# A change to a kernel

A Trainium2 kernel in raw Bass. Each change is traced through the code before it is run; then its result is given, and at the end why.

## The inputs

From the reference program:

~~~python
D_MODEL = 1024
BATCH = 1
SEQ = 512
DEPTH = 1
HEAD_DIM = 64
GRID_W = 64
NA_HEADS = 8
NA_WIN_ROWS = 8
NA_WIN_COLS = 16
NA_QCOL_BLOCK = 16
NA_KCOL_BLOCK = NA_QCOL_BLOCK + NA_WIN_COLS
DIL_CONFIGS = ((128, 1), (512, 4), (2048, 16))
DIL_HEADS_PER_GROUP = 4
DIL_N_GROUPS = len(DIL_CONFIGS)
DIL_QBLOCK = 64
ROT_DIM = HEAD_DIM // 4
ROPE_THETA = 500000.0
NA_WIDTH = NA_HEADS * HEAD_DIM
DIL_WIDTH = DIL_N_GROUPS * DIL_HEADS_PER_GROUP * HEAD_DIM
DIL_OUT_WIDTH = DIL_HEADS_PER_GROUP * HEAD_DIM
IN_WIDTH = 3 * NA_WIDTH + 3 * DIL_WIDTH + 2 * D_MODEL
PEER_HEADS = 8
PEER_NKEYS = 128
PEER_NEXPERTS = PEER_NKEYS * PEER_NKEYS
PEER_QDIM = 256
PEER_TOPK = 16
PEER_CHUNK = 256
PLE_DIM = 256
RMS_EPS = 1e-6
DEPTH_2 = 2
CHUNK = 64
N_EVEN = (DEPTH_2 + 1) // 2
N_ODD = DEPTH_2 // 2
DIFF_HEADS = 4
DIFF_HEAD_DIM = 64
DIFF_V_DIM = 2 * DIFF_HEAD_DIM
DIFF_WIDTH = DIFF_HEADS * DIFF_V_DIM
Q_BLOCK = 128
POOL_WINDOWS = (2, 4, 8, 16)
POOL_GROUPS = len(POOL_WINDOWS)
def setup_inputs(seed=0):
    out = dict(first_inputs(seed))
    for name, value in second_inputs(seed + 1).items():
        if name != "x":
            out[name + "_2"] = value
    return out
def setup_inputs(seed=0):
    import zlib
    import numpy as np
    out = dict(_drawn_inputs(seed))
    spreads = {}
    factors = {'qk_norm_dil': 2.931,
     'norm_ple': 3.419,
     'norm_final_2': 8.08,
     'ab_lambda_2': 3.387,
     'ab_subln_2': 5.201,
     'gla_b_gk_2': 3.288,
     'gla_norm_2': 27.522,
     'norm_ffn_2': 3.887}
    for name, (base, spread) in spreads.items():
        noise = np.random.default_rng([zlib.crc32(name.encode()), seed]).standard_normal(out[name].shape)
        drawn = base * np.exp(spread * noise) if base else spread * noise
        out[name] = jnp.asarray(drawn.astype(out[name].dtype))
    for name, factor in factors.items():
        out[name] = (out[name] * factor).astype(out[name].dtype)
    return out
~~~

## The kernel

This version passes the check below. Parts that the changes do not touch are left out, as marked.

~~~python
from contextlib import ExitStack
import concourse.bass as bass
from concourse import mybir
import numpy as np
F32 = mybir.dt.float32
F32R = mybir.dt.float32r
U32 = mybir.dt.uint32
I32 = mybir.dt.int32
ACT = mybir.ActivationFunctionType
ALU = mybir.AluOpType
AX = mybir.AxisListType
P = 128
T = 512
D = 1024
DC = D // P
# ... lines 16 to 18 left out
RING = 4
# ... lines 20 to 27 left out
DIL0, DIFF0 = 16, 32
# ... lines 29 to 45 left out
T_PLE = T_V + 128
T_AB = T_PLE + 10
T_ABO = T_AB + 16
# ... lines 49 to 63 left out
H_CAT = 40
# ... lines 65 to 84 left out
M_ID, M_D, M_256, M_128, M_64, M_ROT = range(6)
# ... lines 86 to 94 left out
def cat_chunk(n):
    return n // 2 + 4 * (n % 2)
# ... lines 97 to 151 left out
def program(nc, a, out, gates):
    with ExitStack() as ctx:
        sems = {}
        def S(name):
            if name not in sems:
                sems[name] = ctx.enter_context(nc.semaphore(name))
            return sems[name]
# ... lines 159 to 165 left out
        hS = sb("hS", [P, 2, DC, T], F32R)
        ring_at = nc.sbuf_base
        ring = sb("ring", [P, RING, DC, P])
        rhigh = sb("rhigh", [P, RING, DC, P], F32R)
# ... lines 170 to 177 left out
        pb = ctx.enter_context(nc.psum_tensor("pb", [P, 8, 512], F32))
        rlow = over(ring_at, 0, [P, RING, DC, P], F32R)
        def mat(n):
            return mats[:, n, :]
        def col(c):
            return small[:, c:c + 1]
        class Area:
            def __init__(self, at=0):
                self.at = at
            def take(self, *dims, dt=F32):
                size = int(np.prod(dims))
                if dt is F32R:
                    v = over(arena_at, self.at, [P, *dims], dt)
                    self.at += size
                    return v[tuple(slice(None) for _ in range(len(dims) + 1))]
                v = arena[:, self.at:self.at + size]
                self.at += size
                assert self.at <= ARENA, self.at
                if dt is not F32:
                    v = v.bitcast(dt)
                if len(dims) == 1:
                    return v
                names = "abcd"[:len(dims)]
                left = " ".join(names)
                return v.rearrange(f"p ({left}) -> p {left}", **dict(zip(names[1:], dims[1:])))
# ... lines 203 to 218 left out
        hu = [Area(at).take(DC, T, dt=F32R) for at in (at_blk, at_bias)]
        dil12 = A.take(256)
        at_work = A.at
        ropet = A.take(2, T)
        A.at = at_work
# ... lines 224 to 229 stand in the diff
        mt = B.take(2, 2, T)
        acts = nc.dram_tensor("acts", (NK, P, T), F32, kind="Internal").ap()
        actS = Area().take(2, 2, 8, T, dt=F32R)
        ga = Area(2 * 2 * 8 * T).take(2, T)
# ... lines 234 to 266 left out
        F = Area()
        dq = F.take(4, T)
        dk = F.take(4, T)
        dv = F.take(4, T)
        du = F.take(4, T)
        dot = F.take(4, T)
# ... lines 273 to 279 stand in the diff
        lam = F.take(8)
        lamp = F.take(2, HD)
        G = Area()
        lq = G.take(GH, T)
# ... lines 284 to 309 left out
        def _(sp):
# ... lines 311 to 313 left out
            def tile(n, src):
                if n >= RING:
                    sp.wait_ge(S("tile_done"), n - RING + 1)
                sp.dma_start(ring[:, n % RING, :, :], src).then_inc(S(f"w{n % RING}"), 16)
# ... lines 318 to 336 left out
            sp.wait_ge(S("at_max"), 4)
            sp.dma_start(nabias[:, 0, :, :], a["rpb"][2]).then_inc(S("bias2_in"), 16)
            sp.wait_ge(S("at_max"), 16)
# ... lines 340 to 375 left out
            def out_tile(g, j, r):
                n = T_V + 16 * j + r
                sp.wait_ge(S("tile_done"), g * 16 + (n - RING + 1))
                src = a["ev"][bass.ds(g * 16 + (16 * j + r // 8 * 8), 8), :, r % 8, :]
                sp.dma_start(ring[:, n % RING, :, :], src.rearrange("k p o -> p k o"))\
                    .then_inc(S(f"w{n % RING}"), 16)
# ... lines 382 to 407 left out
            sp.dma_start(poolc, a["c_pool"].partition_broadcast(P)).then_inc(S("pool_in"), 16)
            sp.dma_start(poolw, a["poolw"]).then_inc(S("pool_in"), 16)
            sp.dma_start(diffm, a["c_diff"]).then_inc(S("diff_in"), 16)
            tiles(T_AB + 8, T_AB + 24, W_AB + 8)
# ... lines 412 to 429 left out
        def _(gp):
            def split(s, n, g=0, step=0):
                gp.wait_ge(S("w_high"), g * step + rounded(n))
                gp.tensor_tensor(rlow[:, s, :, :], ring[:, s, :, :], rhigh[:, s, :, :].bitcast(F32),
                                 ALU.subtract).then_inc(S("w_split"), 1)
            def splits(n0, n1):
                turns = (n1 - n0) // RING
                if turns > 1:
                    with gp.Fori(0, turns) as g:
                        for n in range(n0, n0 + RING):
                            split(n % RING, n, g, RING)
                    n0 += turns * RING
                for n in range(n0, n1):
                    split(n % RING, n)
            def keep(n):
                gp.wait_ge(S(f"w{n % RING}"), 16 * (n // RING + 1))
                gp.wait_ge(S("w_split"), n)
                gp.sem_inc(S("w_split"), 1)
            splits(0, T_GATE)
            for o in range(DC):
                splits(T_GATE + 3 * o, T_GATE + 3 * o + 2)
                keep(T_GATE + 3 * o + 2)
            splits(T_OUT, T_QUERY)
            splits(T_QUERY, T_PLE)
# ... lines 454 to 464 stand in the diff
                    d2 = ptmp[:, lvl % 2, :]
                    gp.tensor_copy(d2[:, 0:w], src[:, 0:w])
                    gp.tensor_tensor(d2[:, w:T], src[:, w:T], src[:, 0:T - w], ALU.add).then_inc(S("pool_a"), 1)
                    n += 1
                    gp.wait_ge(S("pool_a"), n)
                    src = d2
                gp.tensor_tensor(src, src, poolc[:, gi, :], ALU.mult).then_inc(S("pool_b"), 1)
# ... lines 472 to 477 stand in the diff
        def _(pe):
            mm = pe.matmul
            def three(dst, a_high, a_low, b_high, b_low, start, stop):
                mm(dst, a_high, b_high, start=start, stop=False)
                mm(dst, a_high, b_low, start=False, stop=False)
                return mm(dst, a_low, b_high, start=False, stop=stop)
            def slot(n):
                pe.wait_ge(S("w_split"), n + 1)
                return n % RING
            def norm(k):
                if k == 3:
                    pe.wait_ge(S("x_upd"), X_PLE)
                for c in range(DC):
                    pe.wait_ge(S("sq_done"), 8 * k + c + 1)
                    mm(pb[:, MS_BANK[k], :], mat(M_D), sq[:, c % 2, :], start=c == 0, stop=c == DC - 1)\
                        .then_inc(S("sq_used"), 1)
            def linear(n, bank, h=hS, hwait=None, chunks=range(DC)):
                w = slot(n)
                for i, c in enumerate(chunks):
                    if hwait is not None:
                        pe.wait_ge(S("h_done"), hwait + i + 1)
                    m = three(pb[:, bank, :], rhigh[:, w, c, :], rlow[:, w, c, :], h[:, 0, c, :], h[:, 1, c, :],
                              i == 0, i == DC - 1)
                m.then_inc(S("tile_done"), 1)
            def by_token(dst, n, tokens, h=(hS[:, 0, :, :], hS[:, 1, :, :])):
                slot(n)
                slot(n + 1)
                s0 = n % RING
                dst = dst.rearrange("p (s o) -> p s o", o=P)
                for c in range(DC):
                    m = three(dst, h[0][:, c, tokens], h[1][:, c, tokens], rhigh[:, s0:s0 + 2, c, :],
                              rlow[:, s0:s0 + 2, c, :], c == 0, c == DC - 1)
# ... lines 510 to 514 left out
            for i in range(22):
                if i < 20:
                    if i >= 3:
                        pe.wait_ge(S("qk_normed"), max(i - 3, 1))
                    linear(T_QKNA + i, QK_BANK[i % 4], hwait=0 if i == 0 else None)
                if 1 <= i <= 20:
# ... lines 521 to 523 left out
                    mm(pb[:, 2 + (i - 1) % 2, :], mat(M_64), sq[:, (i - 1) % 2, :], start=True, stop=True)\
                        .then_inc(S("qk_ms"), 1)
                if i >= 10:
# ... lines 527 to 530 left out
                    mm(pb[:, 4 + r % 2, :], mat(M_ROT), qkd[:, r, :], start=True, stop=True)\
                        .then_inc(S("rope_rot"), 1)
            for k, tile0 in enumerate((T_VD12, T_VD12 + 2, T_VA, T_VA + 2, T_VD0)):
                for t in range(TT):
# ... lines 535 to 539 left out
                        pe.wait_ge(S("v_copied"), n - 1)
                    if k < 2:
                        m = by_token(pb[:, 6 + n % 2, 0:2 * P], tile0, tokens_of(t), hu)
                    else:
                        m = by_token(pb[:, 6 + n % 2, 0:2 * P], tile0, tokens_of(t))
# ... lines 545 to 556 stand in the diff
                    if i >= 2:
                        pe.wait_ge(S("at_pt"), s0 + i - 1)
                        if i >= 4:
                            pe.wait_ge(S("at_out"), s0 + i - 3)
                        outp(i - 2).then_inc(S("at_pv"), 1)
            pe.wait_ge(S("v_copied"), 5 * TT)
            pe.wait_ge(S("rope_done"), 12)
            def na_scores(s):
                j, c = divmod(s, 4)
                for e in range(2):
                    k = qkna[e * HD:(e + 1) * HD, 4 + c, :].rearrange("p (r w) -> p r w", w=GW)
                    m = mm(pb[:, (s % 2) * 2 + e, 0:256].rearrange("p (l k) -> p l k", k=NB_WIN),
                           qkna[e * HD:(e + 1) * HD, c, j * P:(j + 1) * P],
                           k[:, :, NA_START[j]:NA_START[j] + NB_WIN], start=True, stop=True)
                return m
            def na_turn(s):
                if s >= 2:
# ... lines 574 to 580 stand in the diff
                if s == 0:
                    pe.wait_ge(S("va_regrouped"), 16 * 32)
                for e in range(2):
                    for half in range(2):
                        h = 2 * c + e
                        m = mm(pb[e * HD:(e + 1) * HD, 6 + s % 2, 0:P],
# ... lines 587 to 590 left out
            attention(16, 0, na_scores, na_turn, na_out)
            pe.wait_ge(S("at_out"), 16)
            def dil_scores(s):
                u, h = divmod(s, 4)
                e = slice((h % 2) * HD, (h % 2 + 1) * HD)
                c = h // 2
                mm(pb[:, (s % 2) * 2, :], qkd[e, c, u:T:4], qkd[e, 6 + c, :], start=True, stop=True)
                for g in (1, 2):
                    m = mm(pb[:, (s % 2) * 2 + 1, (g - 1) * P:g * P], qkd[e, 2 * g + c, u:T:4],
                           qkd[e, 6 + 2 * g + c, u:T:4], start=True, stop=True)
                return m
            def dil_turn(s):
                if s >= 1:
                    pe.wait_ge(S("at_pt"), DIL0 + s)
                for b in range(6):
                    m = pe.transpose(pb[:, 4 + b // 4, (b % 4) * P:(b % 4 + 1) * P],
                                     sc1[:, s % 2, b * P:(b + 1) * P], mat(M_ID))
                return m
            def dil_out(s):
                u, h = divmod(s, 4)
                dst = pb[(h % 2) * HD:(h % 2 + 1) * HD, 6 + s % 2, 0:P]
                for b in range(6):
# ... lines 613 to 616 left out
                    m = mm(dst, v, pt1[:, s % 2, b * P:(b + 1) * P], start=b == 0, stop=b == 5)
                return m
            attention(16, DIL0, dil_scores, dil_turn, dil_out)
            pe.wait_ge(S("at_out"), DIL0 + 16)
            for o in range(DC):
# ... lines 622 to 624 left out
                linear(T_GATE + 3 * o, b0)
                linear(T_GATE + 3 * o + 1, b0 + 1)
                w = slot(T_GATE + 3 * o + 2)
# ... lines 628 to 631 left out
                m.then_inc(S("tile_done"), 1)
            pe.wait_ge(S("h_raw"), H_MIX + 7)
            for o in range(DC):
                if o >= 4:
                    pe.wait_ge(S("x_upd"), o - 3)
                linear(T_OUT + o, o % 4, h=mS, hwait=H_MIX if o == 0 else None)
# ... lines 638 to 658 left out
            def up(n, e, g=0, step=0):
# ... lines 660 to 665 left out
                m.then_inc(S("tile_done"), 1)
            def down(n, e, x, half, g=0, step=0):
# ... lines 668 to 675 left out
                m.then_inc(S("tile_done"), 1)
# ... lines 677 to 680 left out
            for n in range(3):
                for t in range(TT):
                    src = (choice[:, n, t, :] if n < 2 else
                           score[:, t, :, :].rearrange("p h k -> p (h k)"))
                    m = pe.transpose(pb[:, 4 + n, t * P:(t + 1) * P], src, mat(M_ID))
# ... lines 686 to 689 left out
            for t in range(T):
# ... lines 691 to 695 left out
                mm(pb[:, 4 + (t // 4) % 4, (t % 4) * P:(t % 4 + 1) * P], oh2[:, t // 8 % 2, t % 8, :],
# ... lines 697 to 707 left out
            for half in range(2):
                w = slot(T_PLE + 5 * half)
                if half:
                    pe.wait_ge(S("x_upd"), X_PEER + 4)
                for o in range(4):
                    if half == 0 and o == 3:
                        pe.wait_ge(S("std_done"), 3)
                    for c in range(2):
                        m = mm(pb[:, o, :], ring[:, w, o * 2 + c, :], pT[:, c, :], start=c == 0, stop=c == 1)
                m.then_inc(S("tile_done"), 1)
                for o in range(4):
                    if half == 1:
                        pe.wait_ge(S("e_sig"), o + 1)
                    linear(T_PLE + 5 * half + 1 + o, 4 + o, hwait=H_NORM[2] if half == 0 and o == 0 else None)
            norm(3)
            for i in range(8):
                if i >= 4:
                    pe.wait_ge(S("d_copied"), i - 3)
                linear(T_AB + i, i % 4, hwait=H_NORM[3] if i == 0 else None)
            for n in range(2 * TT):
                if n >= 4:
                    pe.wait_ge(S("d_copied"), 8 + n - 3)
                by_token(pb[:, 4 + n % 4, 0:2 * P], T_AB + 8 + 2 * (n // TT), tokens_of(n % TT))\
                    .then_inc(S("dv_done"), 1)
# ... lines 732 to 741 stand in the diff
                    m = mm(pb[:, (s % 2) * 2 + e, 0:(i + 1) * P], dq[e * HD:(e + 1) * HD, h, i * P:(i + 1) * P],
                           dk[e * HD:(e + 1) * HD, h, 0:(i + 1) * P], start=True, stop=True)
                return m
            def diff_turn(s):
                i, h = divmod(s, 4)
# ... lines 747 to 762 stand in the diff
                    pe.wait_ge(S("h_raw"), H_CAT + 2 * h - 2)
                pe.wait_ge(S("do_sq"), h + 1)
                mm(pb[:, h % 2, :], mat(M_128), sq[:, h % 2, :], start=True, stop=True).then_inc(S("do_ms"), 1)
                pe.wait_ge(S("pooled"), h + 1)
                mm(pb[:, 2 + h % 2, :], poolw[:, h, :], du[:, h, :], start=True, stop=True)\
                    .then_inc(S("pool_mm"), 1)
            for o in range(DC):
                if o >= 4:
                    pe.wait_ge(S("x_upd"), X_PLE + o - 3)
                linear(T_ABO + o, 4 + o % 4, hwait=H_CAT if o == 0 else None,
                       chunks=[cat_chunk(n) for n in range(DC)])
# ... lines 774 to 783 left out
            for i in range(8):
                if i >= 4:
                    pe.wait_ge(S("l_copied"), i - 3)
                linear(T_GLA + i, i % 4, hwait=H_NORM[5] if i == 0 else None)
            pe.wait_ge(S("gkw_split"), 1)
            for c in range(DC):
                m = three(pb[0:16, 4, :], gkwh[:, c, :], gkwl[:, c, :], hS[:, 0, c, :], hS[:, 1, c, :],
                          c == 0, c == DC - 1)
            m.then_inc(S("gk_low"), 1)
            for n in range(4 * TT):
# ... lines 794 to 797 left out
                if n % TT == TT - 1:
                    pe.wait_ge(S("lv_done"), n + 1)
                    pe.sem_inc(S("tile_done"), 2)
            pe.wait_ge(S("gkl_copied"), 1)
            pe.wait_ge(S("l_copied"), 8)
            for h in range(GH):
                m = mm(pb[:, h, :], gku[0:16, h * P:(h + 1) * P], gkl[0:16, :], start=True, stop=True)
# ... lines 805 to 866 left out
            for o in range(DC):
                if o >= 4:
                    pe.wait_ge(S("x_upd"), X_F0 + o - 3)
                linear(T_GLO + o, o % 4, hwait=H_LO if o == 0 else None)
# ... lines 871 to 873 left out
        def _(sc):
            eps = col(C_EPS)
            def high(n, dst, src):
                sc.wait_ge(S("h_raw"), n + 1)
                sc.activation(dst, src, ACT.Copy).then_inc(S("h_high"), 1)
            made = [0]
            def parts(n):
                for m in range(made[0], n + 1):
                    if m not in WHOLE:
                        part(m % RING, 16 * (m // RING + 1))
                made[0] = max(made[0], n + 1)
            def part(s, count):
                sc.wait_ge(S(f"w{s}"), count)
                sc.activation(rhigh[:, s, :, :], ring[:, s, :, :], ACT.Copy).then_inc(S("w_high"), 1)
            def norm(k, x_before):
# ... lines 889 to 901 left out
                if k < 7:
                    parts([0, T_QUERY, T_PLE, T_AB, T_F0, T_GLA, T_F1][k] + 2)
                    for c in range(DC):
                        high(H_NORM[k] + c, hS[:, 0, c, :], sq[:, c % 2, :])
            norm(0, 0)
            for i in range(21):
                if i < 20:
                    parts(T_QKNA + i + 3)
                    sc.wait_ge(S("tile_done"), T_QKNA + i + 1)
# ... lines 911 to 924 left out
                if 2 <= i < 18:
                    e, c = divmod(i - 2, DC)
                    if i == 2:
                        sc.wait_ge(S("h_done"), 8)
                    sc.activation(hu[e][:, c, :].rearrange("p (u m) -> p u m", u=4),
                                  hS[:, e, c, :].bitcast(F32).rearrange("p (m u) -> p u m", u=4), ACT.Copy)\
                        .then_inc(S("h_by_u"), 1)
            for n in range(5 * TT):
                if n % TT == 0:
                    parts(T_VD12 + 2 * (n // TT) + 3)
                sc.wait_ge(S("v_done"), n + 1)
                t, h = n % TT, n // TT % 2 * 2 * P
                dst = (vd12[:, t, h:h + 2 * P] if n < 2 * TT else va[:, t, h:h + 2 * P] if n < 4 * TT
# ... lines 938 to 944 stand in the diff
                        exp(i).then_inc(S("at_exp"), 1)
                    if i >= 1:
                        sc.wait_ge(S("at_turned"), s0 + i)
# ... lines 948 to 956 stand in the diff
            attention(16, 0, na_exp,
                      lambda s: sc.activation(pt1[:, s % 2, 0:512], pb[:, 4 + s % 2, :], ACT.Copy))
            def dil_exp(s):
                v = sc1[:, s % 2, :]
                return sc.activation(v, v, ACT.Exp, bias=st1[:, s % 2, 3:4], accum_out=st1[:, s % 2, 4:5])
            def dil_pt(s):
                src = pb[:, 4:6, :].rearrange("p b n -> p (b n)")[:, 0:768]
                return sc.activation(pt1[:, s % 2, :], src, ACT.Copy)
            attention(16, DIL0, dil_exp, dil_pt)
            for o in range(DC + 1):
                if o < DC:
                    for e in range(2):
                        parts(T_GATE + 3 * o + e + 3)
                        sc.wait_ge(S("tile_done"), T_GATE + 3 * o + e + 1)
# ... lines 971 to 974 left out
                if o >= 1:
                    high(H_MIX + o - 1, mS[:, 0, o - 1, :], sq[:, (o - 1) % 2, :])
            for o in range(DC):
                parts(T_OUT + o + 3)
            norm(1, X_MIX)
            for i in range(PH + 1):
                if i < PH:
                    for half in range(2):
                        parts(T_QUERY + 2 * i + half + 3)
                        sc.wait_ge(S("tile_done"), T_QUERY + 2 * i + half + 1)
                        if i >= 2:
                            sc.wait_ge(S("s_done"), i - 1)
                        sc.activation(qh[:, i % 2, half, :], pb[:, (0, 6)[i % 2] + half, :], ACT.Copy)\
                            .then_inc(S("q_copied"), 1)
                if i >= 1:
# ... lines 990 to 992 left out
                    sc.activation(ssb[:, s, :, :].rearrange("p a b -> p (a b)"),
                                  pb[:, b0:b0 + 2, :].rearrange("p b n -> p (b n)"), ACT.Copy)\
                        .then_inc(S("s_copied"), 1)
            def gelu(k):
                parts(T_U + k + 3)
                sc.wait_ge(S("tile_done"), T_U + k + 1)
# ... lines 999 to 1001 left out
            def act_high(e, half, k, g=0, step=0):
                sc.wait_ge(S("e_raw"), g * step + (e + 1))
                sc.activation(actS[:, half, 0, k, :], std[:, k % 2, :], ACT.Copy).then_inc(S("e_high"), 1)
# ... lines 1005 to 1011 left out
            for n in range(3):
                sc.wait_ge(S("ch_turned"), n + 1)
                sc.activation(chT[:, n, :], pb[:, 4 + n, :], ACT.Copy).then_inc(S("ch_copied"), 1)
            for k in range(U_TOP - 2, U_TOP):
                gelu(k)
            for q in range(T // 4):
# ... lines 1018 to 1023 left out
                sc.activation(gbuf[:, b % 2, :, t0:t0 + 4], src, ACT.Copy).then_inc(S("gb_copied"), 1)
# ... lines 1025 to 1032 left out
            with sc.Fori(0, 7) as g:
                for r in range(16):
                    if r % 8 == 0:
                        sc.wait_ge(S("tile_done"), g * 16 + (T_V + r))
                    act_high(8 + r, (r // 8 + 1) % 2, r % 8, g, 16)
                    m = T_V + r + 3
                    part(m % RING, g * 64 + 16 * (m // RING + 1))
            made[0] = T_V + 115
            for r in range(112, NK):
                if r < 120:
                    if r == 112:
                        sc.wait_ge(S("tile_done"), T_V + r)
                    act_high(8 + r, 1, r % 8)
                parts(T_V + r + 3)
            def hidden(t0, e0, func):
                for i, (kind, j) in enumerate(ffn_tiles()):
                    parts(min(t0 + i + 3, T_END - 1))
# ... lines 1050 to 1052 left out
                    sc.wait_ge(S("tile_done"), t0 + i + 1)
# ... lines 1054 to 1061 left out
            for o in range(DC):
                parts(T_PLE + 4 + o + (o >= 4))
                sc.wait_ge(S("tile_done"), T_PLE + 2 + o + (o >= 4))
# ... lines 1065 to 1068 left out
            for i in range(8):
                parts(T_AB + i + 3)
                sc.wait_ge(S("tile_done"), T_AB + i + 1)
                dst = dq[:, i, :] if i < 4 else dk[:, i - 4, :]
                sc.activation(dst, pb[:, i % 4, :], ACT.Copy, scale=0.125 if i < 4 else 1.0)\
                    .then_inc(S("d_copied"), 1)
            for n in range(2 * TT):
                if n % TT == 0:
                    parts(T_AB + 8 + 2 * (n // TT) + 3)
                sc.wait_ge(S("dv_done"), n + 1)
# ... lines 1079 to 1101 stand in the diff
                    sc.wait_ge(S("do_ms"), h - 1)
                sc.activation(sq[:, h % 2, :], dot[:, h, :], ACT.Square).then_inc(S("do_sq"), 1)
                sc.wait_ge(S("do_ms"), h + 1)
                if h >= 2:
                    sc.wait_ge(S("do_rstd"), h - 1)
# ... lines 1107 to 1113 stand in the diff
                hidden(t0, 128 + 32 * layer, ACT.Relu)
            ffn(4, 0, T_F0, X_AB)
            norm(5, X_F0)
            for i in range(8):
                parts(T_GLA + i + 3)
                sc.wait_ge(S("tile_done"), T_GLA + i + 1)
                dst2 = lq[:, i, :] if i < 4 else lk[:, i - 4, :]
                sc.activation(dst2, pb[:, i % 4, :], ACT.Copy, scale=float(P ** -0.5) if i < 4 else 1.0)\
                    .then_inc(S("l_copied"), 1)
            sc.wait_ge(S("gk_low"), 1)
            sc.activation(gkl[0:16, :], pb[0:16, 4, :], ACT.Copy).then_inc(S("gkl_copied"), 1)
            for n in range(4 * TT):
                if n % TT == 0:
                    parts(T_GLA + 8 + 2 * (n // TT) + 3)
                sc.wait_ge(S("lv_done"), n + 1)
                h = n // TT * 2 * P
                sc.activation(lv[:, n % TT, h:h + 2 * P], pb[:, 6 + n % 2, 0:2 * P], ACT.Copy)\
# ... lines 1131 to 1139 left out
            for i in range(8):
                parts(T_GLA + 16 + i + 3)
                sc.wait_ge(S("tile_done"), T_GLA + 16 + i + 1)
                sc.activation(lg[:, i, :], pb[:, 6 + i % 2, :], ACT.Silu).then_inc(S("lg_copied"), 1)
            parts(T_GLO + 3)
# ... lines 1145 to 1149 left out
            sc.activation(lkt.rearrange("p t h k -> p (t h k)"),
                          pb[:, 0:4, :].rearrange("p b n -> p (b n)"), ACT.Copy).then_inc(S("lkt_copied"), 1)
# ... lines 1152 to 1182 left out
        def _(ve):
            def norm(k):
# ... lines 1185 to 1187 left out
                if k == 7:
                    for c in range(DC):
                        ve.scalar_tensor_tensor(xT[:, c, :], xT[:, c, :], col(C_GAIN + 8 * k + c), rstd[:, 0, :],
                                                ALU.mult, ALU.mult).then_inc(S("final_done"), 1)
                    return
                split(H_NORM[k],
                      lambda c, to: ve.scalar_tensor_tensor(to, xT[:, c, :], col(C_GAIN + 8 * k + c),
                                                            rstd[:, 0, :], ALU.mult, ALU.mult),
                      sq, lambda c: c, hS)
            def split(h0, write, tmp, chunk, dst):
                for c in range(DC + 1):
                    if c < DC:
                        if c >= 2:
                            ve.wait_ge(S("h_done"), h0 + c - 1)
                        write(c, tmp[:, c % 2, :]).then_inc(S("h_raw"), 1)
                    if c >= 1:
                        ve.wait_ge(S("h_high"), h0 + c)
                        ve.tensor_tensor(dst[:, 1, chunk(c - 1), :], tmp[:, (c - 1) % 2, :],
                                         dst[:, 0, chunk(c - 1), :].bitcast(F32), ALU.subtract).then_inc(S("h_done"), 1)
            norm(0)
            ve.wait_ge(S("rope_in"), 16)
            for i in range(22):
                if i < 20:
# ... lines 1211 to 1218 left out
                    if i < 4:
                        raw, rs = (v.rearrange("p (r j w) -> p r j w", j=NA_BLOCKS, w=NB_COLS) for v in (raw, rs))
                        for j in range(NA_BLOCKS):
                            m = ve.scalar_tensor_tensor(
                                dst1[:, j * P:(j + 1) * P].rearrange("p (r w) -> p r w", w=NB_COLS),
                                raw[:, :, j, :], col(gain), rs[:, :, j, :], ALU.mult, ALU.mult)
                    else:
                        m = ve.scalar_tensor_tensor(dst1, raw, col(gain), rs, ALU.mult, ALU.mult)
                    m.then_inc(S("qk_normed"), 1)
                if i >= 10:
# ... lines 1229 to 1232 left out
                    ve.tensor_tensor(ropet[:, r % 2, :], pb[:, 4 + r % 2, :], rope[:, 1, :], ALU.mult)\
                        .then_inc(S("rope_sin"), 1)
                    ve.tensor_tensor(qkd[:, r, :], qkd[:, r, :], rope[:, 0, :], ALU.mult)\
                        .then_inc(S("rope_cos"), 1)
                    ve.wait_ge(S("rope_sin"), r + 1)
# ... lines 1238 to 1256 stand in the diff
                                                stat[:, s % 2, e:e + 1])
                m.then_inc(S("at_max"), 1)
                ve.wait_ge(S("at_max"), s0 + s + 1)
                if joint:
                    ve.tensor_tensor(stat[:, s % 2, 2:3], stat[:, s % 2, 0:1], stat[:, s % 2, 1:2], ALU.max)\
                        .then_inc(S("dil_max2"), 1)
                    ve.wait_ge(S("dil_max2"), s + 1)
                    ve.tensor_scalar(stat[:, s % 2, 3:4], stat[:, s % 2, 2:3], -1.0, None, ALU.mult)\
                        .then_inc(S("at_neg"), 1)
                else:
                    ve.tensor_scalar(stat[:, s % 2, 2:4], stat[:, s % 2, 0:2], -1.0, None, ALU.mult)\
                        .then_inc(S("at_neg"), 1)
            def na_max(s):
                j, c = divmod(s, 4)
                if s == 0:
                    ve.wait_ge(S("rope_done"), 12)
# ... lines 1273 to 1285 stand in the diff
                j, c = divmod(s, 4)
                if s == 0:
# ... lines 1288 to 1294 stand in the diff
                    ve.wait_ge(S("dil_in"), 32)
                    ve.wait_ge(S("at_turned"), 16)
                smax_of(DIL0, s, [(sc1[:, s % 2, 0:512], pb[:, (s % 2) * 2, :], dil0[:, u, :]),
                                   (sc1[:, s % 2, 512:768], pb[:, (s % 2) * 2 + 1, 0:256], dil12)],
                        st1, joint=True)
            def dil_prob(s):
                ve.reciprocal(st1[:, s % 2, 6:7], st1[:, s % 2, 4:5]).then_inc(S("at_rsum"), 1)
                ve.wait_ge(S("at_rsum"), DIL0 + s + 1)
                v = sc1[:, s % 2, :]
                return ve.tensor_scalar(v, v, st1[:, s % 2, 6:7], None, ALU.mult)
            def dil_outp(s):
# ... lines 1306 to 1312 stand in the diff
                ve.wait_ge(S("tile_done"), T_GATE + 3 * o + 3)
                ve.wait_ge(S("sig_done"), 2 * o + 2)
                ve.tensor_tensor(mt[:, o % 2, :, :], pb[:, b0 + 2:b0 + 4, :], sig[:, o % 2, :, :], ALU.mult)\
                    .then_inc(S("gated"), 1)
                ve.wait_ge(S("gated"), o + 1)
                return ve.tensor_tensor(to, mt[:, o % 2, 0, :], mt[:, o % 2, 1, :], ALU.add)
            split(H_MIX, merge, sq, lambda c: c, mS)
            def add_x(c, bank):
                return ve.tensor_tensor(xT[:, c, :], pb[:, bank, :], xT[:, c, :], ALU.add)\
                    .then_inc(S("x_upd"), 1)
            for o in range(DC):
                ve.wait_ge(S("tile_done"), T_OUT + o + 1)
# ... lines 1325 to 1327 left out
            for i in range(PH):
# ... lines 1329 to 1348 left out
                ve.tensor_tensor(cand.rearrange("p t (a b) -> p t a b", b=16),
                                 top[:, 0:4, :].unsqueeze(3).to_broadcast([P, 4, 16, 16]),
                                 top[:, 4:8, :].unsqueeze(2).to_broadcast([P, 4, 16, 16]), ALU.add)\
# ... lines 1352 to 1392 left out
                for e in range(2):
                    ve.tensor_reduce(choice[:, e, :, i * 16:(i + 1) * 16],
                                     oneh[:, e, :, :].rearrange("p (t k) j -> p t k j", k=16),
                                     AX.X, ALU.add).then_inc(S("sel_done"), 1)
# ... lines 1397 to 1415 left out
            for t in range(T):
# ... lines 1417 to 1422 left out
                ve.tensor_scalar(oh1[:, t % 8, :], iota, chT[:, 0, t:t + 1], chT[:, 2, t:t + 1],
                                 ALU.is_equal, ALU.mult).then_inc(S("oh_done"), 1)
# ... lines 1425 to 1428 left out
            def gated(e, g=0):
# ... lines 1430 to 1433 left out
                ve.tensor_tensor(std[:, e % 2, :], va_in[:, e % 4, :], gtile[:, e % 4, :], ALU.mult)\
                    .then_inc(S("e_raw"), 1)
            def add_down(n, x, g=0, step=0):
                ve.wait_ge(S("tile_done"), g * step + (n + 1))
# ... lines 1438 to 1458 left out
            for o in range(DC):
                ve.wait_ge(S("e_sig"), o + 1)
                ve.tensor_tensor(et[:, o % 2, :], pb[:, o % 4, :], esig[:, o % 2, :], ALU.mult)\
                    .then_inc(S("e_mul"), 1)
                ve.wait_ge(S("e_mul"), o + 1)
                ve.tensor_tensor(xT[:, o, :], xT[:, o, :], et[:, o % 2, :], ALU.add).then_inc(S("x_upd"), 1)
            ve.wait_ge(S("x_upd"), X_PLE)
            norm(3)
            for e in range(2):
                l0 = C_LAM + 2 * e * HD
                m = ve.tensor_tensor_reduce(lamp[:, e, :], small[:, l0:l0 + HD], small[:, l0 + HD:l0 + 2 * HD],
                                            1.0, 0.0, ALU.mult, ALU.add, lam[:, e:e + 1])
            m.then_inc(S("lam_dot"), 1)
            ve.wait_ge(S("lam_exp"), 1)
            ve.tensor_tensor(lam[:, 4:5], lam[:, 3:4], lam[:, 2:3], ALU.subtract).then_inc(S("lam_a"), 1)
            ve.wait_ge(S("lam_a"), 1)
            ve.tensor_scalar(lam[:, 5:6], lam[:, 4:5], -LAM_INIT, None, ALU.add).then_inc(S("lam_b"), 1)
            ve.wait_ge(S("lam_b"), 1)
            def diff_max(s):
# ... lines 1478 to 1499 stand in the diff
                    ve.wait_ge(S("do_std"), h + 1)
                    ve.reciprocal(rstd[:, h % 2, :], std[:, h % 2, :]).then_inc(S("do_rstd"), 1)
                    ve.wait_ge(S("do_rstd"), h + 1)
                    if h == 0:
                        ve.wait_ge(S("at_out"), DIFF0 + 16)
                    return ve.scalar_tensor_tensor(to, dot[:, h, :], col(C_SUBLN), rstd[:, h % 2, :],
# ... lines 1506 to 1513 stand in the diff
            def ffn(k, layer, t0, x0):
                ve.wait_ge(S("x_upd"), x0)
                norm(k)
                for i, (kind, j) in enumerate(ffn_tiles()):
# ... lines 1518 to 1523 left out
                    ve.tensor_tensor(std[:, j % 2, :], ga[:, j % 2, :], ga[:, j % 2, :], ALU.mult)\
# ... lines 1525 to 1538 left out
            for h in range(GH):
                m = ve.tensor_scalar(la[:, h, :], pb[:, h, :], col(C_BGK + h), 0.0, ALU.add, ALU.min)
# ... lines 1541 to 1546 left out
            ve.tensor_scalar(laf, laf, 1.0 / 16, None, ALU.mult).then_inc(S("la_c"), 1)
            ve.wait_ge(S("la_c"), 1)
            for h in range(GH):
                m = ve.tensor_tensor_scan(lb[:, h, :], scan, la[:, h, :], 0.0, ALU.mult, ALU.add)
# ... lines 1551 to 1563 left out
            ve.tensor_tensor(lks[:, 0, :], lks[:, 0, :], lkf, ALU.mult).then_inc(S("lkd_done"), 1)
# ... lines 1565 to 1600 left out
            ve.tensor_tensor(lqs[:, 0, :], lqs[:, 0, :], lqf, ALU.mult).then_inc(S("lqe_done"), 1)
# ... lines 1602 to 1613 left out
            def gated_heads(n, to):
# ... lines 1615 to 1619 left out
                ve.scalar_tensor_tensor(loT[:, n, :], loT[:, n, :], col(C_GLAN + n), rstd[:, h % 2, :],
                                        ALU.mult, ALU.mult).then_inc(S("lo_normed"), 1)
# ... lines 1622 to 1624 left out
            for o in range(DC):
                ve.wait_ge(S("tile_done"), T_GLO + o + 1)
# ... lines 1627 to 1701 left out
~~~

## The check

Each version is built for the chip and then run in the instruction-level simulator with its race detector on. The run must end, and the outputs must be finite and agree with the reference within bounds. A version can fail by a data race, a semaphore race, a deadlock, NaN or inf, wrong values, a read of memory that it has not written, or a refusal by the build. The simulator fills memory that was never written with NaN and refuses most reads of bytes that still belong to an earlier tile. The race detector takes semaphore waits and drains, with what follows from them, as order. Queue order serves between TensorE's matmuls and transposes, except in the row-tile case below; on another engine it does not order a compute instruction's write after an earlier compute instruction's read, whatever the distance. It also counts as data races, when nothing orders them, two engines on one PSUM bank and 32-partition quadrant, reads included; two matmuls from different row tiles of one tiling mode into one bank and quadrant; and two Pool instructions in which different Q7 cores both read or both write the same 16 partitions, the cores being counted from each operand's start partition. A wait on an engine's compute instruction covers its earlier compute instructions. Most reads of SBUF or PSUM bytes last written under another tensor's name are refused, padding included.

## Change 1, to the kernel above

~~~diff
--- before.py
+++ after.py
@@ -224,6 +224,7 @@
         sc1 = A.take(2, 768)
         pt1 = A.take(2, 768)
         st1 = A.take(2, 8)
+        sc1n = sc1.rearrange("p a b -> p (a b)").rearrange("p (a b) -> p a b", a=3)
         mS = Area(0).take(2, DC, T, dt=F32R)
         B = Area(2 * DC * T)
         sig = B.take(2, 2, T)
@@ -273,7 +274,7 @@
         poolc = F.take(4, T)
         poolw = F.take(4, P)
         diffm = F.take(T)
-        dsc = F.take(2, 2, T)
+        dsc = F.take(3, 2, T)
         dpt = F.take(2, T)
         st2 = F.take(2, 8)
         ptmp = F.take(2, T)
@@ -454,11 +455,11 @@
             for half in range(2):
                 keep(T_PLE + 5 * half)
                 splits(T_PLE + 5 * half + 1, T_PLE + 5 * half + 5)
-            splits(T_AB, T_ABO + RING)
+            splits(T_AB, T_ABO)
             gp.wait_ge(S("pool_in"), 32)
-            gp.wait_ge(S("d_copied"), 20)
             n = 0
             for gi in range(4):
+                gp.wait_ge(S("d_copied"), 16 + gi + 1)
                 src = du[:, gi, :]
                 for lvl in range(gi + 1):
                     w = 1 << lvl
@@ -472,6 +473,7 @@
                 gp.wait_ge(S("pool_b"), gi + 1)
                 gp.tensor_tensor(du[:, gi, :], src, du[:, gi, :], ALU.subtract).then_inc(S("pooled"), 1)
                 gp.wait_ge(S("pooled"), gi + 1)
+                splits(T_ABO + gi, T_ABO + gi + 1)
             splits(T_ABO + RING, T_F0)
             splits(T_F0, T_END)
         @block.tensor
@@ -545,12 +547,15 @@
                     m.then_inc(S("v_done"), 1)
                 pe.wait_ge(S("v_done"), TT * (k + 1))
                 pe.sem_inc(S("tile_done"), 2)
-            def attention(n, s0, scores, turn, outp):
+            def attention(n, s0, scores, turn, outp, beside=None):
+                scores(0).then_inc(S("at_scores"), 1)
                 for i in range(n + 2):
-                    if i < n:
-                        if i >= 2:
-                            pe.wait_ge(S("at_max"), s0 + i - 1)
-                        scores(i).then_inc(S("at_scores"), 1)
+                    if i + 1 < n:
+                        if i >= 1:
+                            pe.wait_ge(S("at_max"), s0 + i)
+                        scores(i + 1).then_inc(S("at_scores"), 1)
+                    if beside is not None and i < n:
+                        beside(i)
                     if 1 <= i <= n:
                         pe.wait_ge(S("at_prob"), s0 + i)
                         turn(i - 1).then_inc(S("at_turned"), 1)
@@ -574,7 +579,7 @@
                     pe.wait_ge(S("at_pt"), s - 1)
                 for b in range(4):
                     m = pe.transpose(pb[:, 4 + s % 2, b * P:(b + 1) * P],
-                                     sc1[:, s % 2, b * P:(b + 1) * P], mat(M_ID))
+                                     sc1n[:, s % 3, b * P:(b + 1) * P], mat(M_ID))
                 return m
             def na_out(s):
                 j, c = divmod(s, 4)
@@ -732,10 +737,19 @@
                 if n % TT == TT - 1:
                     pe.wait_ge(S("dv_done"), n + 1)
                     pe.sem_inc(S("tile_done"), 2)
-            for i in range(4):
-                pe.wait_ge(S("d_copied"), 4 + i + 1)
-                linear(T_AB + 12 + i, i)
-            pe.wait_ge(S("d_copied"), 20)
+            pe.wait_ge(S("d_copied"), 16)
+            def pool_in(i):
+                j, r = divmod(i, 4)
+                n = T_AB + 12 + j
+                if r == 0:
+                    slot(n)
+                    if j >= 1:
+                        pe.wait_ge(S("d_copied"), 16 + j)
+                for c in range(2 * r, 2 * r + 2):
+                    m = three(pb[:, 7, :], rhigh[:, n % RING, c, :], rlow[:, n % RING, c, :], hS[:, 0, c, :],
+                              hS[:, 1, c, :], c == 0, c == DC - 1)
+                if r == 3:
+                    m.then_inc(S("tile_done"), 1)
             def diff_scores(s):
                 i, h = divmod(s, 4)
                 for e in range(2):
@@ -747,16 +761,16 @@
                 if s >= 2:
                     pe.wait_ge(S("at_pt"), DIFF0 + s - 1)
                 for b in range(i + 1):
-                    m = pe.transpose(pb[:, 4 + s % 2, b * P:(b + 1) * P], dsc[:, s % 2, 0, b * P:(b + 1) * P],
+                    m = pe.transpose(pb[:, 4 + s % 2, b * P:(b + 1) * P], dsc[:, s % 3, 0, b * P:(b + 1) * P],
                                      mat(M_ID))
                 return m
             def diff_out(s):
                 i, h = divmod(s, 4)
                 for b in range(i + 1):
-                    m = mm(pb[:, 6 + s % 2, 0:P], dv[:, b, h * P:(h + 1) * P], dpt[:, s % 2, b * P:(b + 1) * P],
+                    m = mm(pb[:, 6, s % 2 * P:(s % 2 + 1) * P], dv[:, b, h * P:(h + 1) * P], dpt[:, s % 2, b * P:(b + 1) * P],
                            start=b == 0, stop=b == i)
                 return m
-            attention(16, DIFF0, diff_scores, diff_turn, diff_out)
+            attention(16, DIFF0, diff_scores, diff_turn, diff_out, pool_in)
             for h in range(4):
                 if h >= 2:
                     pe.wait_ge(S("do_std"), h - 1)
@@ -938,7 +952,7 @@
                        else vd0[:, t, :])
                 sc.activation(dst, pb[:, 6 + n % 2, 0:2 * P], ACT.Copy).then_inc(S("v_copied"), 1)
             parts(T_GATE + 3)
-            def attention(n, s0, exp, pt):
+            def attention(n, s0, exp, pt, beside=None):
                 for i in range(n + 1):
                     if i < n:
                         sc.wait_ge(S("at_neg"), s0 + i + 1)
@@ -948,9 +962,11 @@
                         if i >= 3:
                             sc.wait_ge(S("at_pv"), s0 + i - 2)
                         pt(i - 1).then_inc(S("at_pt"), 1)
+                    if beside is not None:
+                        beside(i)
             def na_exp(s):
                 for e in range(2):
-                    v = sc1[:, s % 2, e * 256:(e + 1) * 256]
+                    v = sc1n[:, s % 3, e * 256:(e + 1) * 256]
                     m = sc.activation(v, v, ACT.Exp, bias=st1[:, s % 2, 2 + e:3 + e],
                                       accum_out=st1[:, s % 2, 4 + e:5 + e])
                 return m
@@ -1079,23 +1095,27 @@
                 h = n // TT * 2 * P
                 sc.activation(dv[:, n % TT, h:h + 2 * P], pb[:, 4 + n % 4, 0:2 * P], ACT.Copy)\
                     .then_inc(S("d_copied"), 1)
-            for i in range(4):
-                parts(T_AB + 12 + i + 3)
-                sc.wait_ge(S("tile_done"), T_AB + 12 + i + 1)
-                sc.activation(du[:, i, :], pb[:, i, :], ACT.Copy).then_inc(S("d_copied"), 1)
+            parts(T_AB + 15)
             sc.wait_ge(S("lam_dot"), 1)
             sc.activation(lam[:, 2:4], lam[:, 0:2], ACT.Exp).then_inc(S("lam_exp"), 1)
-            parts(T_ABO + 3)
+            def pool_in(i):
+                if i >= 6 and i % 4 == 2:
+                    parts(T_ABO + i // 4 - 1)
+                if i >= 4 and i % 4 == 0:
+                    j = i // 4 - 1
+                    sc.wait_ge(S("tile_done"), T_AB + 12 + j + 1)
+                    sc.activation(du[:, j, :], pb[:, 7, :], ACT.Copy).then_inc(S("d_copied"), 1)
             def diff_exp(s):
                 w = (s // 4 + 1) * P
                 for e in range(2):
-                    v = dsc[:, s % 2, e, 0:w]
+                    v = dsc[:, s % 3, e, 0:w]
                     m = sc.activation(v, v, ACT.Exp, bias=st2[:, s % 2, 2 + e:3 + e],
                                       accum_out=st2[:, s % 2, 4 + e:5 + e])
                 return m
             attention(16, DIFF0, diff_exp,
                       lambda s: sc.activation(dpt[:, s % 2, 0:(s // 4 + 1) * P],
-                                              pb[:, 4 + s % 2, 0:(s // 4 + 1) * P], ACT.Copy))
+                                              pb[:, 4 + s % 2, 0:(s // 4 + 1) * P], ACT.Copy), pool_in)
+            parts(T_ABO + 3)
             sc.wait_ge(S("at_out"), DIFF0 + 16)
             for h in range(4):
                 if h >= 2:
@@ -1107,7 +1127,7 @@
                 sc.activation(std[:, h % 2, :], pb[:, h % 2, :], ACT.Sqrt, bias=col(C_EPS + 2),
                               scale=1.0 / (1.0 - LAM_INIT) ** 2).then_inc(S("do_std"), 1)
                 for n in ((), (0, 1), (2, 3), (4, 5, 6, 7))[h]:
-                    high(H_CAT + n, hS[:, 0, cat_chunk(n), :], ptmp[:, n % 2, :])
+                    high(H_CAT + n, hS[:, 0, cat_chunk(n), :], dsc[:, 0, n % 2, :])
             parts(T_F0 + 2)
             def ffn(k, layer, t0, x0):
                 norm(k, x0)
@@ -1238,19 +1258,19 @@
                     ve.wait_ge(S("rope_cos"), r + 1)
                     ve.tensor_tensor(qkd[:, r, :], qkd[:, r, :], ropet[:, r % 2, :], ALU.add)\
                         .then_inc(S("rope_done"), 1)
-            def attention(n, s0, smax, norm_p, outp):
-                for i in range(n + 2):
+            def attention(n, s0, buffers, smax, norm_p, outp):
+                for i in range(n + 3):
+                    if i < n:
+                        ve.wait_ge(S("at_scores"), s0 + i + 1)
+                        if i >= buffers:
+                            ve.wait_ge(S("at_turned"), s0 + i - buffers + 1)
+                        smax(i)
                     if 1 <= i <= n:
                         ve.wait_ge(S("at_exp"), s0 + i)
                         norm_p(i - 1).then_inc(S("at_prob"), 1)
-                    if i < n:
-                        ve.wait_ge(S("at_scores"), s0 + i + 1)
-                        if i >= 2:
-                            ve.wait_ge(S("at_turned"), s0 + i - 1)
-                        smax(i)
-                    if i >= 2:
-                        ve.wait_ge(S("at_pv"), s0 + i - 1)
-                        outp(i - 2).then_inc(S("at_out"), 1)
+                    if i >= 3:
+                        ve.wait_ge(S("at_pv"), s0 + i - 2)
+                        outp(i - 3).then_inc(S("at_out"), 1)
             def smax_of(s0, s, parts, stat, joint=False):
                 for e, (dst, src, mask) in enumerate(parts):
                     m = ve.tensor_tensor_reduce(dst, src, mask, 1.0, -3e38, ALU.add, ALU.max,
@@ -1273,13 +1293,13 @@
                     ve.wait_ge(S("bias_in"), 16)
                 if s == 12:
                     ve.wait_ge(S("bias2_in"), 16)
-                smax_of(0, s, [(sc1[:, s % 2, e * 256:(e + 1) * 256], pb[:, (s % 2) * 2 + e, 0:256],
+                smax_of(0, s, [(sc1n[:, s % 3, e * 256:(e + 1) * 256], pb[:, (s % 2) * 2 + e, 0:256],
                                    nabias[:, NA_SLOT[j], 2 * c + e, :]) for e in range(2)], st1)
             def na_prob(s):
                 ve.reciprocal(st1[:, s % 2, 6:8], st1[:, s % 2, 4:6]).then_inc(S("at_rsum"), 1)
                 ve.wait_ge(S("at_rsum"), s + 1)
                 for e in range(2):
-                    v = sc1[:, s % 2, e * 256:(e + 1) * 256]
+                    v = sc1n[:, s % 3, e * 256:(e + 1) * 256]
                     m = ve.tensor_scalar(v, v, st1[:, s % 2, 6 + e:7 + e], None, ALU.mult)
                 return m
             def na_outp(s):
@@ -1288,7 +1308,7 @@
                     ve.wait_ge(S("va_regrouped"), 16 * 32)
                 dst = naT[:, c, :].rearrange("p (r w) -> p r w", w=GW)[:, :, j * NB_COLS:(j + 1) * NB_COLS]
                 return ve.tensor_copy(dst, pb[:, 6 + s % 2, 0:P].rearrange("p (r w) -> p r w", w=NB_COLS))
-            attention(16, 0, na_max, na_prob, na_outp)
+            attention(16, 0, 3, na_max, na_prob, na_outp)
             def dil_max(s):
                 u, h = divmod(s, 4)
                 if s == 0:
@@ -1306,7 +1326,7 @@
                 u, h = divmod(s, 4)
                 e = slice((h % 2) * HD, (h % 2 + 1) * HD)
                 return ve.tensor_copy(dilT[e, h // 2, u:T:4], pb[e, 6 + s % 2, 0:P])
-            attention(16, DIL0, dil_max, dil_prob, dil_outp)
+            attention(16, DIL0, 2, dil_max, dil_prob, dil_outp)
             ve.wait_ge(S("at_out"), DIL0 + 16)
             def merge(o, to):
                 b0 = (o % 2) * 4
@@ -1478,22 +1498,21 @@
                 w = (s // 4 + 1) * P
                 if s == 0:
                     ve.wait_ge(S("diff_in"), 16)
-                smax_of(DIFF0, s, [(dsc[:, s % 2, e, 0:w], pb[:, (s % 2) * 2 + e, 0:w], diffm[:, T - w:T])
+                smax_of(DIFF0, s, [(dsc[:, s % 3, e, 0:w], pb[:, (s % 2) * 2 + e, 0:w], diffm[:, T - w:T])
                                     for e in range(2)], st2)
             def diff_prob(s):
                 w = (s // 4 + 1) * P
                 ve.reciprocal(st2[:, s % 2, 6:8], st2[:, s % 2, 4:6]).then_inc(S("at_rsum"), 1)
                 ve.wait_ge(S("at_rsum"), DIFF0 + s + 1)
-                v1, v2 = dsc[:, s % 2, 0, 0:w], dsc[:, s % 2, 1, 0:w]
-                ve.tensor_scalar(v1, v1, st2[:, s % 2, 6:7], None, ALU.mult)
-                ve.tensor_scalar(v2, v2, st2[:, s % 2, 7:8], lam[:, 5:6], ALU.mult, ALU.mult)\
-                    .then_inc(S("diff_both"), 1)
+                v1, v2 = dsc[:, s % 3, 0, 0:w], dsc[:, s % 3, 1, 0:w]
+                ve.tensor_scalar(st2[:, s % 2, 5:6], st2[:, s % 2, 7:8], lam[:, 5:6], None, ALU.mult)
+                ve.tensor_scalar(v1, v1, st2[:, s % 2, 6:7], None, ALU.mult).then_inc(S("diff_both"), 1)
                 ve.wait_ge(S("diff_both"), s + 1)
-                return ve.tensor_tensor(v1, v1, v2, ALU.add)
+                return ve.scalar_tensor_tensor(v1, v2, st2[:, s % 2, 5:6], v1, ALU.mult, ALU.add)
             def diff_outp(s):
                 i, h = divmod(s, 4)
-                return ve.tensor_copy(dot[:, h, i * P:(i + 1) * P], pb[:, 6 + s % 2, 0:P])
-            attention(16, DIFF0, diff_max, diff_prob, diff_outp)
+                return ve.tensor_copy(dot[:, h, i * P:(i + 1) * P], pb[:, 6, s % 2 * P:(s % 2 + 1) * P])
+            attention(16, DIFF0, 3, diff_max, diff_prob, diff_outp)
             def cat(n, to):
                 h = n // 2
                 if n % 2 == 0:
@@ -1506,8 +1525,7 @@
                                                    ALU.mult, ALU.mult)
                 ve.wait_ge(S("pool_mm"), h + 1)
                 return ve.tensor_scalar(to, pb[:, 2 + h % 2, :], col(C_POOL + h), None, ALU.mult)
-            ve.wait_ge(S("pooled"), 4)
-            split(H_CAT, cat, ptmp, cat_chunk, hS)
+            split(H_CAT, cat, dsc[:, 0, :, :], cat_chunk, hS)
             for o in range(DC):
                 ve.wait_ge(S("tile_done"), T_ABO + o + 1)
                 add_x(o, 4 + o % 4)
~~~

### Trace

1. The hunks in order.
 - `sc1n`: a three-slot view [P, 3, 512] of the 1536 floats of `sc1`.
 - `dsc`: two slots become three, each [2, T].
 - Pool: splits stop at T_ABO, `d_copied` is waited per group, and one split of T_ABO+gi follows each group.
 - PE `attention`: scores run one turn ahead and a `beside` hook is added.
 - `na_turn`: reads `sc1n[s % 3]`.
 - PE pool projection: moved into `pool_in`, in bank 7, in quarters.
 - `diff_turn`: reads `dsc[s % 3]`. `diff_out`: both parities now lie in bank 6, columns 0:128 and 128:256.
 - ACT `attention`: `beside` added; the exps use the three slots; du copies come from bank 7 inside the turns; `high` reads `dsc[:, 0]`.
 - DVE `attention`: smax before norm, output copy one turn later, a `buffers` parameter; `diff_prob` fused through st2 column 5; `cat` uses `dsc[:, 0]` and the `pooled` wait is dropped.

2. `sc1n` and its slots. 3 × 512 = 1536 = 2 × 768, so the view fits exactly, under the same tensor. DVE smax(i) waits `at_turned` ≥ i - 2 for three buffers, that is, turn(i-3) is done. smax(3) waits 1, turn(0), the last reader of slot 0. Dilated attention returns to `sc1` with two slots, and its s == 0 branch keeps `ve.wait_ge(S("at_turned"), 16)`. The reuse is closed.

3. Does the new order deadlock? PE issues scores(0), then in turn i scores(i+1) after `at_max` ≥ s0+i, which is smax(i-1). DVE turn i needs `at_scores` ≥ s0+i+1, supplied by PE turn i-1. Turn 0: smax(0) on scores(0); PE issues scores(1) without a wait. PE turn 1 waits at_max s0+1, then at_prob s0+1, given by norm_p(0) in DVE turn 1, which first needs smax(1) on scores(1), already issued. For dilated attention smax(2) waits at_turned s0+1, turn(0), in PE turn 1, which needs norm_p(0) from DVE turn 1. DVE turn 18 copies outp(15), needing at_pv s0+16 from PE turn 17. No cycle.

4. Score banks and statistics. scores(2) rewrites banks 0 and 1 after at_max s0+1, which follows smax(0)'s reads. smax(s) writes st columns 0 to 3 after norm_p(s-2) waited at_exp s0+s-1, so exp(s-2) has read its bias. exp(s) writes columns 4 and 5 after at_neg of s, issued after norm_p(s-2). Closed.

5. `diff_prob`. The reciprocal reads 4:6, and the wait on `at_rsum` precedes the write of column 5. The fused instruction then waits `diff_both`, whose increment is on the later of the two preceding ops and covers both. Its inputs v1, v2 and the pointer scalar lie in SBUF from partition 0. exp(s+2) rewrites column 5 only after at_neg of smax(s+2), issued a DVE turn later. Closed.

6. The pool projection. pool_in(0..3) makes tile T_AB+12 in bank 7, and pool_in(4) waits `d_copied` ≥ 17. ACT copies at its turn 4 after tile_done T_AB+13, which PE posts in its turn 3. The last copy, j = 3, is at ACT turn 16 of range(17). PE's bank 7 writes and ACT's read are ordered by tile_done and d_copied. Only bank 7 is used, which `diff_out` has vacated. after `parts(T_AB+15)` tiles 12 to 15 are all rounded beforehand; `parts(T_ABO)` at turn 6 needs a slot freed by tile_done T_AB+13, already reached. Closed.

7. `diff_out`. The old destination was `pb[:, 6 + s % 2, 0:P]`, alternating banks. The new one is `pb[:, 6, s % 2 * P:(s % 2 + 1) * P]`, and DVE reads `pb[:, 6, ...]` through `tensor_copy`. Can PE write outp(1) while DVE copies out output 0? Both touch bank 6 on all four quadrants, in different columns. The Trainium skill on PSUM says that two engines collide on bank and quadrant even when their columns are disjoint.

8. PE's waits before outp(j), in PE turn j+2: `at_pt` ≥ s0+j+1, and if j+2 ≥ 4, `at_out` ≥ s0+j-1, which covers copies 0 to j-2 only. For j = 1 (turn 3) there is no at_out wait at all. For j = 5 (turn 7) it waits at_out 32+4, copies 0 to 3; copy 4 is not covered. The column halves keep the bytes of j apart from those of j-1, but do not protect the bank against j-1.

9. Does another chain order copy j-1 before outp(j)? Take j = 1. PE turn 3 first waits at_max 32+3 (smax(2)) for scores(4), then at_prob 32+3 (norm_p(2)) before turn(2). DVE turn 3 runs smax(3), then norm_p(2), then waits at_pv 33 and copies output 0. The at_prob increment sits on the norm, before the copy, and a wait covers earlier instructions, not later ones. ACT's pt(1) depends on turn(1), and no printed ACT wait in the attention loop is on at_out. pool_in waits only on splits and d_copied; d_copied comes from ACT copies that wait tile_done. So nothing puts the copy before outp(1).

10. In the other direction, does the copy wait for outp(1)? It waits at_pv ≥ 33, met by outp(0). norm_p(2) waits exp(2), smax(3) waits scores(3) and turn(0); none needs outp(1), which PE issues after turn(2), itself behind norm_p(2). The pair is unordered both ways. In time both follow norm_p(2) closely: PE makes one transpose and one matmul while DVE runs the copy. The same shape repeats up to j = 15: PE turn 17 waits at_out 32+14, leaving copy 14 free against outp(15).

11. Remaining places. `split` through `dsc[:, 0]`: cat(0) waits at_out 48 before its write, so all turns are over. Dropping `pooled` matters little, since `ptmp` is no longer the temporary. The 4 KiB growth of `dsc` cannot be totalled, as ARENA is in the lines left out.

12. Weighing: slots, score banks, statistics and pool hand-off close. Bank 6 is shared by TensorE writes and VectorE copies of neighbouring turns with no wait between them, on every schedule from diff turn 3 onward. The race detector should report a PSUM bank conflict, before any value is compared.

Verdict before the run: it fails with a data race (chance of passing: 4 in 100).

### Result

The version failed with a data race.

~~~text
PsumBankConflict: PSUM bank conflict (core 0): PE WRITE(pb) and the earlier DVE READ(pb) both use PSUM bank 6, partitions 0-31, and nothing orders them: the earlier instruction is DVE instruction #2064 and engine PE is only synchronized with DVE instructions through #2063.
Prior Instruction I-22104 : DVE TensorCopy wait:S[at_pv]>=33 out=[dt.float32@s_arena_set+8192:[[28100, 128], [1, 128]]] in=[dt.float32@pb_set+3072:[[4096, 128], [1, 128]]]  update:S[at_out]++1
Current Instruction I-10635 :  PE Matmult wait:S[at_pt]>=34 out=[dt.float32@pb_set+3200:[[4096, 128], [1, 128]]] in=[dt.float32@s_arena_set+16896:[[28100, 128], [1, 128]], dt.float32@s_arena_set+4224:[[28100, 128], [1, 128]]] start_tensor_calc=True stop_tensor_calc=True tile_size=(128, 128) tile_position=(0, 0)  update:S[at_pv]++1
~~~

## Trying a fix

Steps 7 to 10 found it: `at_pv` 33 is copy 0, PE's `at_pt` 34 is `diff_out(1)`, both in bank 6. PE must wait for the preceding copy. Also, `pool_in(4)` on PE awaits `d_copied` 17 before `turn(3)`, which ACT needs before that copy; ACT must copy in turn 3.

~~~diff
--- before.py
+++ after.py
@@ -766,4 +766,6 @@
                 return m
             def diff_out(s):
+                if s >= 1:
+                    pe.wait_ge(S("at_out"), DIFF0 + s)
                 i, h = divmod(s, 4)
                 for b in range(i + 1):
@@ -1102,6 +1104,6 @@
                 if i >= 6 and i % 4 == 2:
                     parts(T_ABO + i // 4 - 1)
-                if i >= 4 and i % 4 == 0:
-                    j = i // 4 - 1
+                if i % 4 == 3:
+                    j = i // 4
                     sc.wait_ge(S("tile_done"), T_AB + 12 + j + 1)
                     sc.activation(du[:, j, :], pb[:, 7, :], ACT.Copy).then_inc(S("d_copied"), 1)
~~~

Before `diff_out(s)` PE now holds `at_out` at DIFF0 + s, so copies 0 to s-1 are done. Copy s-1 needs only `diff_out(s-1)` and norms PE has already awaited, so no cycle arises. ACT's copies in turns 3, 7, 11 and 15 await tiles PE finishes in the same turns, before PE's next `d_copied` wait. All four copies remain. The likely remaining risk is a hidden conflict in the code after the attention or in left-out lines. Chance of passing: 86 in 100.

The patched version passed the check.

The run bears out both hunks together. It never tested ACT's hunk alone, so the deadlock rests on the code, and no chip ran this version. The `at_out` wait cures the conflict by ordering the two accesses, at the price of any overlap between matmul s and copy s-1. For this attention it makes the kept wait from i = 4 redundant. All four projection copies stay inside the turns, and the printed lines show no other place to mend.

## Why change 1 failed

The rule, that two engines in one PSUM bank and 32-partition quadrant must be ordered, reads and disjoint columns included, comes from the check and the Trainium skill's PSUM page. Before the change `6 + s % 2` put neighbouring outputs in different banks, so a wait that covered copies up to j-2 sufficed. On a chip, an overlap of the two would raise a collision error and could give wrong data.

The second fault has its own rule: an engine must not wait for an increment that depends on something it issues only later. It was read from the code; no run showed it.

The trace in hindsight. Steps 8 and 9 decided it.

Step 6 is false in closing the pool hand-off ("Closed"), and step 3's "No cycle" left the hook out. On PE `beside(4)` stands ahead of `turn(3)`, while ACT's hook in turn 4 comes after its wait for that transpose. The reported race lies in PE's turn 3, likely met before this wait in turn 4. Step 12 repeats the error with "pool hand-off close".

Step 9's answer, that no other chain orders the copy, is borne out by the result. The arena total stayed open for left-out lines; the patched version did build and run.

To carry over. When outputs that alternated between PSUM banks are packed into one, recheck that a wait covers the immediately preceding evacuation; and when work is slipped into an engine's turn, check that its wait does not depend, even through another engine, on something the waiting engine issues only later.
